# A change to a kernel

A Trainium2 kernel in raw Bass. Each change is traced through the code before it is run; then its result is given, and at the end why.

## The inputs

From the reference program:

~~~python
D_MODEL = 1024
BATCH = 1
SEQ = 256
DEPTH = 1
N_META = 16
CONV_DIM = 512
CONV_WIDTH = 31
N_HEADS = 8
QK_NOPE_DIM = 64
QK_ROPE_DIM = 32
QK_HEAD_DIM = QK_NOPE_DIM + QK_ROPE_DIM
V_HEAD_DIM = 64
Q_LORA_RANK = 256
KV_LORA_RANK = 128
ROPE_THETA = 10000.0
Q_BLOCK = 128
N_BRANCHES = 2
N_EXPERTS = 32
TOP_K = 4
D_FF = 1024
SWIGLU_LIMIT = 7.0
SWIGLU_ALPHA = 1.702
MOE_BLOCK = 256
NORM_EPS = 1e-6
NEG_INF = -1e30
COLS_CONV = 2 * CONV_DIM
COLS_Q = Q_LORA_RANK
COLS_KV = KV_LORA_RANK + QK_ROPE_DIM
COLS_GATE = N_BRANCHES * D_MODEL
IN_COLS = COLS_CONV + COLS_Q + COLS_KV + COLS_GATE
SPLITS = (COLS_CONV, COLS_CONV + COLS_Q, COLS_CONV + COLS_Q + COLS_KV)
kernel_name = 'hybrid_meta_conv_mla_moe_layer'
_drawn_inputs = setup_inputs
def setup_inputs(seed: int = 0) -> dict:
    key = jax.random.key(seed)
    ks = jax.random.split(key, 32)
    f32 = jnp.float32
    def w(k, shape, fan_in):
        return jax.random.normal(k, shape, f32) * (fan_in ** -0.5)
    def gain(k, shape):
        return 1.0 + 0.02 * jax.random.normal(k, shape, f32)
    def bias(k, shape, s=0.02):
        return s * jax.random.normal(k, shape, f32)
    Dp = DEPTH
    return {
        'x': jax.random.normal(ks[0], (BATCH, SEQ, D_MODEL), f32),
        'meta_tokens': jax.random.normal(ks[1], (N_META, D_MODEL), f32),
        'attn_norm_w': gain(ks[2], (Dp, D_MODEL)),
        'w_in': w(ks[3], (Dp, D_MODEL, IN_COLS), D_MODEL),
        'conv_dw_w': w(ks[4], (Dp, CONV_WIDTH, CONV_DIM), CONV_WIDTH),
        'conv_dw_b': bias(ks[5], (Dp, CONV_DIM)),
        'conv_ln_w': gain(ks[6], (Dp, CONV_DIM)),
        'conv_ln_b': bias(ks[7], (Dp, CONV_DIM)),
        'conv_pw2_w': w(ks[8], (Dp, CONV_DIM, D_MODEL), CONV_DIM),
        'q_a_norm_w': gain(ks[9], (Dp, Q_LORA_RANK)),
        'w_q_b': w(ks[10], (Dp, Q_LORA_RANK, N_HEADS * QK_HEAD_DIM), Q_LORA_RANK),
        'kv_a_norm_w': gain(ks[11], (Dp, KV_LORA_RANK)),
        'w_kv_b': w(ks[12], (Dp, KV_LORA_RANK, N_HEADS * (QK_NOPE_DIM + V_HEAD_DIM)), KV_LORA_RANK),
        'q_norm_w': gain(ks[13], (Dp, QK_HEAD_DIM)),
        'k_norm_w': gain(ks[14], (Dp, QK_HEAD_DIM)),
        'w_o_mla': w(ks[15], (Dp, N_HEADS * V_HEAD_DIM, D_MODEL), N_HEADS * V_HEAD_DIM),
        'gate_b': bias(ks[16], (Dp, COLS_GATE)),
        'w_out': w(ks[17], (Dp, D_MODEL, D_MODEL), D_MODEL),
        'ffn_norm_w': gain(ks[18], (Dp, D_MODEL)),
        'router_w': w(ks[19], (Dp, D_MODEL, N_EXPERTS), D_MODEL),
        'router_b': bias(ks[20], (Dp, N_EXPERTS), 0.01),
        'w_gate_up': w(ks[21], (Dp, N_EXPERTS, D_MODEL, 2 * D_FF), D_MODEL),
        'b_gate_up': bias(ks[22], (Dp, N_EXPERTS, 2 * D_FF)),
        'w_down': w(ks[23], (Dp, N_EXPERTS, D_FF, D_MODEL), D_FF),
        'b_down': bias(ks[24], (Dp, N_EXPERTS, D_MODEL)),
    }
def setup_inputs(seed=0):
    import zlib
    import numpy as np
    out = dict(_drawn_inputs(seed))
    spreads = {}
    factors = {'kv_a_norm_w': 3.008,
     'q_norm_w': 4.393,
     'k_norm_w': 3.296,
     'gate_b': 3.162,
     'b_gate_up': 5.309,
     'b_down': 6.093}
    for name, (base, spread) in spreads.items():
        noise = np.random.default_rng([zlib.crc32(name.encode()), seed]).standard_normal(out[name].shape)
        drawn = base * np.exp(spread * noise) if base else spread * noise
        out[name] = __import__('jax').numpy.asarray(drawn.astype(out[name].dtype))
    for name, factor in factors.items():
        out[name] = (out[name] * factor).astype(out[name].dtype)
    return out
~~~

## The kernel

This version passes the check below. Parts that the changes do not touch are left out, as marked.

~~~python
from contextlib import ExitStack
import numpy as np
import concourse.bass as bass
from concourse import mybir
F32 = mybir.dt.float32
BF16 = mybir.dt.bfloat16
I32 = mybir.dt.int32
U32 = mybir.dt.uint32
ALU = mybir.AluOpType
ACT = mybir.ActivationFunctionType
AX_X = mybir.AxisListType.X
P = 128
D = 1024
KD = D // P
SEQ = 256
META = 16
L = SEQ + META
CONV = 512
CT = CONV // P
TAPS = 31
PAD = TAPS - 1 - META
H = 8
NOPE, ROPE, VD = 64, 32, 64
# ... lines 24 to 29 left out
E = 32
# ... lines 31 to 33 left out
EXTRA = SEQ * TOPK // SLOTS
GC, GR = 4, 2
DC, DR = 2, 4
# ... lines 37 to 40 left out
C_ID, C_ONE, C_TRI, C_MASK, C_IOTA, C_RK, C_RQ, C_SEL, C_END = 0, 128, 256, 384, 656, 912, 1008, 1072, 1104
R_ATTN, R_DWB, R_LNW, R_LNB, R_QA, R_KVA, R_GB, R_FFN, R_END = 0, 8, 12, 16, 20, 22, 23, 39, 47
def constants():
# ... lines 44 to 47 left out
    c[:, C_MASK + 144:C_MASK + 272] = np.triu(np.full((P, P), NEG), 1)
# ... lines 49 to 51 left out
    inv = np.float32(10000.0) ** (-np.arange(half, dtype=np.float32) / np.float32(half))
    for col, first in [(C_RK, 0), (C_RK + 32, 128), (C_RK + 64, 256), (C_RQ, META), (C_RQ + 32, META + 128)]:
        ang = (first + np.arange(P)).astype(np.float32)[:, None] * inv[None, :].astype(np.float32)
        c[:, col:col + half] = np.cos(ang)
# ... lines 56 to 69 stand in the diff
    order += [(("kvb", t, c), "v_ready", 2 * t + c + 1) for t in range(3) for c in range(2)]
    order += [("kpet", "kraw_ready", 1)] + conv(2)
    order += [(("qb", t, c), "qraw_ready", 2 * t + c + 1) for t in range(2) for c in range(2)] + conv(3)
    order += [(("kt", t, c), "kT_ready", 2 * t + c + 1) for t in range(3) for c in range(2 if t < 2 else 1)]
    order += [(("qt", t, c), "qT_ready", 2 * t + c + 1) for t in range(2) for c in range(2)]
    for i, (job, release, value) in enumerate(order):
        add(job, (6 + i) % 8, release, value)
    for s in range(2 * H):
        add(("gate", s), 2 + s % 2, "gT_ready", s + 1)
        add(("s", s), 4 + s % 2, "max_ready", s + 1)
        add(("pt", s), 6 + s % 2, "probT_ready", s + 1)
        if s % 4 == 0:
            add(("ot", s // 4), s // 4 % 2, "oT_ready", s // 4 + 1)
# ... lines 83 to 101 left out
    return plan, turns
def layer(nc, a, out):
    plan, turns = bank_plan()
    ctx = ExitStack()
    with ctx:
        named = {}
        def sem(name):
            named[name] = ctx.enter_context(nc.semaphore(name))
            return named[name]
        GU, DN, W = 16384, 8192, 12248
        arena = ctx.enter_context(nc.sbuf_tensor("arena", [P, 2 * GU + DN + W], F32))
        psum = ctx.enter_context(nc.psum_tensor("psum", [P, 8, 512], F32))
        def words(at, n):
            return arena[:, at:at + n]
        def grid(at, x, y):
            return words(at, x * y).rearrange("p (x y) -> p x y", x=x)
        A0, B0, D0, W0 = 0, GU, 2 * GU, 2 * GU + DN
        gu = [[grid((A0, B0)[i] + 4096 * c, GR, 2 * FF) for c in range(GC)] for i in range(2)]
        dn = [grid(D0 + 4096 * h, DR, D) for h in range(DC)]
        RING = 6
        win = [grid(A0 + 2048 * s, KD, 256) for s in range(RING)]
        at = A0 + 2048 * RING
        hnT = grid(at, KD, L); at += KD * L
        qnT = grid(at, 2, SEQ); at += 2 * SEQ
        ckvn = words(at, L); at += L
        sqq = grid(at, 2, SEQ); at += 2 * SEQ
        sqk = words(at, L); at += L
        kpeT = words(at, L)
        wo = grid(D0, 4, D)
        pw2 = grid(D0 + 4096, 4, D)
        xpos = grid(B0, 3, D)
        junk = words(B0 + 4096, D)
        head_sq = [words(B0, 3 * H * HD), words(B0 + 3 * H * HD, 2 * H * HD)]
        gT = grid(B0, 16, SEQ)
        mixT = grid(B0 + 4096, KD, SEQ)
        hc = grid(B0 + 6144, CT, PAD + L)
        sqc = grid(B0 + 6144, CT, SEQ)
        half_mix = grid(B0 + 6144, 2, SEQ)
        rsb = words(B0 + 7296, L)
        rsb2 = words(B0 + 7296 + L, SEQ)
        h1 = grid(B0, 2, D)
        xn = grid(B0 + 2048, 2, D)
        rest = words(B0 + 6144, D)
        hT = [grid(B0 + 7168, KD, P), grid(B0 + 4096, KD, P)]
        at = B0 + 8192
        q = grid(at, 2, H * HD); at += 2 * H * HD
        kk = grid(at, 3, H * HD); at += 3 * H * HD
        v = grid(at, 3, H * VD); at += 3 * H * VD
        wqb = grid(at, 2, H * HD); at += 2 * H * HD
        wkvb = words(at, H * 128)
        rows = grid(B0 + 8192, 2, P)
        wout = grid(B0 + 8192, KD, D)
        const = words(W0, C_END)
        at = W0 + C_END
        par = words(at, R_END); at += R_END
        dw = words(at, TAPS * CT); at += TAPS * CT
# ... lines 158 to 173 stand in the diff
        wp = [grid(at + 256 * i, 2, P) for i in range(2)]; at += 512
        ph = [words(at + 64 * i, 64).bitcast(BF16).rearrange("p (t s) -> p t s", t=2) for i in range(2)]; at += 128
        pick = [words(at + 64 * i, 64) for i in range(2)]; at += 128
        xe = [grid(at + 1024 * i, KD, SLOTS) for i in range(2)]
        sT = [grid(at + 1024 * i + 512, 2, P) for i in range(2)]
        bdown = words(at + 1024, D); at += 2048
        fnw = words(at, D)
        rwt = grid(at + D, KD, E)
        tk = words(at + D + 512, 512)
        router_bias = tk[:, 384:384 + E]
        gateT = tk[:, 128:384]
        g_s = words(at, 512); at += 512
        sg = words(at, 512)
        aT = grid(at, 4, P); at += 512
        a_s = words(at, 512); at += 512
        y_s = words(at, 512); at += 512
        assert at <= W0 + W
        ov_s = words(at, 320)
        assert at + 320 <= W0 + W
        ysb = grid(A0, 4, 512)
        ident, ones = const[:, C_ID:C_ID + P], const[:, C_ONE:C_ONE + P]
# ... lines 195 to 204 left out
        hsq, warm, tables = cols(111, 16), cols(127, 1), cols(368, 16)
        qscale, qnscale = cols(320, 16), cols(336, 16)
        rankp, gate, maskt = (cols(i, 64).rearrange("p (t e) -> p t e", t=2) for i in (128, 192, 256))
        ovf = cols(320, 16)
# ... lines 209 to 215 stand in the diff
        in_wout, in_res, in_router, in_bias = sem("in_wout"), sem("in_res"), sem("in_router"), sem("in_bias")
# ... lines 217 to 223 stand in the diff
                     "lncent_ready lnsq_ready lnvar_ready lnroot_ready lny_ready silu_ready ymix_ready mix_ready "
                     "h1_ready h1ss_ready h1var_ready h1root_ready xn_ready hT_ready hi_ready rest_ready "
                     "mid_ready split_ready wout_used router_ready logits_ready top_ready exp4_ready mask_ready rank_ready "
                     "cnt_ready gate_ready gateT_ready overflow_ready gu_done dn_done built gathered "
                     "xe_ready turned sT_ready g_ready a_step sg_ready act_ready aT_done aT_ready y_ready scattered "
                     "fin_act fin_dve stored").split():
            sem(name)
        S = type("Semaphores", (), named)
        block = ctx.enter_context(nc.Block())
        TR = [P, P, META]
        pieces = ["kv", "q"] + [("c", j) for j in range(CT)] + [("g", j) for j in range(8)]
        win_parts = {"kv": [(0, COL_KV, KVL + ROPE)], "q": [(0, COL_Q, QL)]}
        win_parts.update({("c", j): [(0, P * j, P), (P, CONV + P * j, P)] for j in range(CT)})
        win_parts.update({("g", j): [(0, COL_G + 256 * j, 256)] for j in range(8)})
        piece_at = {name: (i % RING, 16 * sum(len(win_parts[pieces[k]]) for k in range(i % RING, i + 1, RING)))
                    for i, name in enumerate(pieces)}
        piece_used = {"kv": (S.kpe_ready, 1), "q": (S.squares, 2)}
        piece_used.update({("c", j): (S.csig_ready, j + 1) for j in range(CT)})
# ... lines 242 to 244 left out
        def span(t):
            return META + P * (t + 1)
# ... lines 247 to 249 left out
        def _(sp):
            sp.dma_start(xpos[0:META, 2, :], x[2 * P - META:SEQ, :]).then_inc(in_x[2], 16)
            sp.dma_start(xpos[0:META, 0, :], a["meta_tokens"]).then_inc(in_x[0], 16)
            sp.dma_start(xpos[META:P, 0, :], x[0:P - META, :]).then_inc(in_x[0], 16)
            sp.dma_start(xpos[:, 1, :], x[P - META:2 * P - META, :]).then_inc(in_x[1], 16)
            def load_win(i):
# ... lines 256 to 258 left out
                src = w_in.rearrange("(k p) c -> p k c", p=P)
                for to, frm, n in win_parts[name]:
                    sp.dma_start(win[slot][:, :, to:to + n], src[:, :, frm:frm + n]).then_inc(in_win[slot], 16)
            for i in range(2):
                load_win(i)
            sp.dma_start(const[:, P:C_END], a["const"][:, P:C_END]).then_inc(in_const, 16)
            for i in range(2, 4):
                load_win(i)
            sp.dma_start(wkvb, a["w_kv_b"][0]).then_inc(in_wkvb, 16)
            sp.dma_start(wqb, a["w_q_b"][0].rearrange("(k p) c -> p k c", p=P)).then_inc(in_wqb, 16)
            for i in range(4, 10):
# ... lines 270 to 276 stand in the diff
                src = weights_gu[e:e + 1] if isinstance(e, int) else weights_gu[bass.ds(e, 1)]
                src = src[:, c * GR * P:(c + 1) * GR * P, :].rearrange("a (p j) f -> p (a j) f", j=GR)
                sp.dma_start(gu[i][c], src).then_inc(in_gu[i][c], 16)
            def load_dn(e, h):
                src = weights_dn[e:e + 1] if isinstance(e, int) else weights_dn[bass.ds(e, 1)]
                src = src[:, h * DR * P:(h + 1) * DR * P, :].rearrange("a (p j) f -> p (a j) f", j=DR)
                sp.dma_start(dn[h], src).then_inc(in_dn[h], 16)
            def load_last():
                src = weights_dn[E - 1, DR * P:2 * DR * P, :].rearrange("(p j) f -> p j f", j=DR)
                for j in range(DR):
                    sp.dma_start(dn[1][:, j, :], src[:, j, :]).then_inc(in_last[j], 16)
            sp.wait_ge(*piece_used["g", 3])
            load_gu(0, 0, 1)
# ... lines 290 to 296 stand in the diff
            sp.dma_start(rwt, a["router_w"][0].rearrange("(k p) e -> p k e", p=P)).then_inc(in_router, 16)
            sp.dma_start(router_bias, a["router_b"][0].partition_broadcast(P)).then_inc(in_router, 16)
            for c in (0, 3):
# ... lines 300 to 355 left out
        def _(pool):
            nc.gpsimd.memset(small, 1.0).then_inc(S.cols_clear, 1)
            pool.wait_ge(S.cols_clear, 1)
            nc.gpsimd.memset(eps, EPS).then_inc(S.cols_clear, 1)
            with nc.allow_non_contiguous_dma(reason="one value a partition"):
                for to, src in [(knc, "k_norm_w"), (qnc, "q_norm_w")]:
                    pool.dma_start(to[0:NOPE, :], a[src][0, 0:NOPE].rearrange("(p a) -> p a", a=1)
                                   ).then_inc(in_cols, 16)
            for to, src in [(knr, "k_norm_w"), (qnr, "q_norm_w")]:
                pool.dma_start(to, a[src][0, NOPE:HD].partition_broadcast(P)
                               ).then_inc(in_cols, 16)
# ... lines 367 to 372 stand in the diff
                               ).then_inc(in_bias, 16)
            pool.wait_ge(S.ymix_ready, 4)
            pool.dma_start(bdown[0:E, :], a["b_down"][0]).then_inc(in_bias, 16)
        @block.tensor
        def _(pe):
            mm = nc.tensor.matmul
            def fill(job):
                bank, turn, _ = plan[job]
                if turn:
                    release, value = plan[turns[bank][turn - 1]][2]
                    pe.wait_ge(named[release], value)
                return psum[:, bank, :]
# ... lines 385 to 395 stand in the diff
                pe.wait_ge(S.xs_ready, i + 1)
                b = fill(job)
                for k in range(4 if t < 2 else 8):
                    kt = 4 * c + k
# ... lines 400 to 406 stand in the diff
                for k in range(KD):
                    last = mm(b, win[slot][:, k, c0:c0 + m], hnT[:, k, n0:n0 + n], start=(k == 0),
                              stop=(k == KD - 1))
                return last
            filled("ckv", project(fill("ckv")[:, 0:L], "kv", 0, P, 0, L))
            b = fill("kpe")
            for k in range(KD):
                g = k % 4
                last = mm(b[ROPE * g:ROPE * (g + 1), 0:L], win[piece_at["kv"][0]][:, k, P:P + ROPE], hnT[:, k, :],
                          start=(k < 4), stop=(k >= 4))
            filled("kpe", last)
            b = fill("q")
            for j in range(2):
                last = project(b[:, j * SEQ:(j + 1) * SEQ], "q", P * j, P, META, SEQ)
            filled("q", last)
            def conv_tile(j):
                filled(("ca", j), project(fill(("ca", j))[:, 0:L], ("c", j), 0, P, 0, L))
                filled(("cg", j), project(fill(("cg", j))[:, 0:L], ("c", j), P, P, 0, L))
            conv_tile(0)
            pe.wait_ge(in_const, 16)
            pe.wait_ge(S.squares, 1)
            filled("ssk", mm(fill("ssk")[:, 0:L], ones, sqk, start=True, stop=True))
            pe.wait_ge(S.squares, 2)
            b = fill("ssq")[:, 0:SEQ]
            for j in range(2):
                last = mm(b, ones, sqq[:, j, :], start=(j == 0), stop=(j == 1))
            filled("ssq", last)
# ... lines 434 to 436 left out
            for t in range(3):
                for c in range(2):
                    filled(("kvb", t, c), mm(fill(("kvb", t, c))[0:TR[t], :], ckvn[:, t * P:t * P + TR[t]],
                                             wkvb[:, c * 512:(c + 1) * 512], start=True, stop=True))
            pe.wait_ge(S.kpe_ready, 1)
            b = fill("kpet")
            for t in range(3):
                last = mm(b[0:TR[t], t * ROPE:(t + 1) * ROPE], kpeT[:, t * P:t * P + TR[t]], sel, start=True, stop=True)
            filled("kpet", last)
# ... lines 446 to 448 left out
            for t in range(2):
                for c in range(2):
                    b = fill(("qb", t, c))[:, 0:384]
                    for k in range(2):
                        last = mm(b, qnT[:, k, t * P:(t + 1) * P], wqb[:, k, c * 384:(c + 1) * 384],
                                  start=(k == 0), stop=(k == 1))
                    filled(("qb", t, c), last)
            conv_tile(3)
            pe.wait_ge(S.k_ready, 1)
            for t in range(3):
                r = TR[t]
                for c in range(2 if t < 2 else 1):
                    b = fill(("kt", t, c))
                    for i in range(4 if t < 2 else 8):
                        h = 4 * c + i
                        last = nc.tensor.transpose(b[0:HD, r * i:r * (i + 1)], kk[0:r, t, h * HD:(h + 1) * HD],
                                                   ident[0:r, 0:r])
                    filled(("kt", t, c), last)
            pe.wait_ge(S.q_ready, 1)
            for t in range(2):
                for c in range(2):
                    b = fill(("qt", t, c))
                    for i in range(4):
                        h = 4 * c + i
                        last = nc.tensor.transpose(b[0:HD, P * i:P * (i + 1)], q[:, t, h * HD:(h + 1) * HD], ident)
                    filled(("qt", t, c), last)
            def scores(s):
                h, t = s // 2, s % 2
                filled(("s", s), mm(fill(("s", s))[:, 0:span(t)], qT[0:HD, h, t * P:(t + 1) * P],
                                    kT[0:HD, h, 0:span(t)], start=True, stop=True))
            def gate_tile(s, first, last):
                b = fill(("gate", s)) if first == 0 else psum[:, plan["gate", s][0], :]
                slot, value = piece_at["g", s // 2]
                pe.wait_ge(in_win[slot], value)
                for k in range(first, last):
                    ins = mm(b[:, 0:SEQ], win[slot][:, k, P * (s % 2):P * (s % 2) + P], hnT[:, k, META:META + SEQ],
                             start=(k == 0), stop=(k == KD - 1))
# ... lines 486 to 492 stand in the diff
            gate_tile(0, 0, KD)
# ... lines 494 to 530 stand in the diff
                    m = 2 * job[1] + i
                    for k in range(4):
                        last = mm(b[:, i * SEQ:(i + 1) * SEQ], w[:, k, m * P:(m + 1) * P], act_t[:, k, :],
                                  start=(k == 0), stop=(k == 3))
                filled(job, last)
# ... lines 536 to 538 left out
            pe.wait_ge(S.conv_step, CT * TAPS)
            b = fill("lnmu")[:, 0:SEQ]
            for j in range(CT):
                last = mm(b, ones, acc[:, j, :], start=(j == 0), stop=(j == CT - 1))
            filled("lnmu", last)
            for j in range(1, 4):
                if j == 2:
                    pe.wait_ge(S.lnsq_ready, 1)
                    b = fill("lnvar")[:, 0:SEQ]
                    for c in range(CT):
                        last = mm(b, ones, sqc[:, c, :], start=(c == 0), stop=(c == CT - 1))
# ... lines 550 to 555 stand in the diff
                mixer(("yc", j), pw2, acc)
            pe.wait_ge(in_wout, 16)
            def total(t, c):
                return psum[:, 2 * t + c, :]
            def project_out(t, first, last):
                for k in range(first, last):
                    pe.wait_ge(S.mix_ready, k // 2 + 1)
                    for c in range(2):
                        ins = mm(total(t, c), mixT[:, k, t * P:(t + 1) * P], wout[:, k, c * 512:(c + 1) * 512],
                                 start=False, stop=False, skip_group_check=True)
                        if k == KD - 1:
                            filled(("ho", t, c), ins)
                    if t == 1 and k in (1, 3, 5):
                        ins.then_inc(S.wout_used, 1)
            def turn_state(t):
                for c in range(2):
                    pe.wait_ge(S.h1_ready, 2 * t + c + 1)
                    b = fill(("ht", t, c))
                    for k in range(4):
                        kt = 4 * c + k
                        last = nc.tensor.transpose(b[:, k * P:(k + 1) * P], h1[:, t, kt * P:(kt + 1) * P], ident)
                    filled(("ht", t, c), last)
            def router(t):
                pe.wait_ge(S.router_ready, 1)
                b = fill(("lg", t))[:, 0:E]
                for k in range(KD):
                    if k % 4 == 0:
                        pe.wait_ge(S.hT_ready, 2 * t + k // 4 + 1)
                    last = mm(b, hT[t][:, k, :], rwt[:, k, :], start=(k == 0), stop=(k == KD - 1))
                filled(("lg", t), last)
            project_out(0, 0, KD)
# ... lines 587 to 590 left out
            project_out(1, 4, KD)
            pe.wait_ge(S.mask_ready, 1)
            b, count_bank = fill("rank"), fill("cnt")
            mm(b[:, 0:E], tri, maskt[:, 0, :], start=True, stop=True)
            mm(b[:, E:2 * E], ones, maskt[:, 0, :], start=True, stop=False)
            mm(count_bank[:, 0:E], ones, maskt[:, 0, :], start=True, stop=False)
# ... lines 597 to 599 left out
            filled("rank", mm(b[:, E:2 * E], tri, maskt[:, 1, :], start=False, stop=True))
            filled("cnt", mm(count_bank[:, 0:E], ones, maskt[:, 1, :], start=False, stop=True))
            def free(bank):
                release, value = plan[turns[bank][-1]][2]
                pe.wait_ge(named[release], value)
            def down_biases():
# ... lines 606 to 609 left out
                for t in range(2):
                    for c in range(2):
                        mm(total(t, c), gateT[0:E, t * P:(t + 1) * P], bdown[0:E, c * 512:(c + 1) * 512],
                           start=False, stop=False, skip_group_check=True)
            G, U, X, Y = (psum[:, bank, :] for bank in range(4, 8))
# ... lines 615 to 624 left out
            def turn(n, i):
# ... lines 626 to 628 left out
                last.then_inc(S.turned, 1)
# ... lines 630 to 657 left out
            def down(n, loads, in_pieces=False):
                pe.wait_ge(S.aT_ready, n + 1)
                for h in range(DC):
                    if h == 0 or not in_pieces:
                        pe.wait_ge(in_dn[h], loads[h])
                    for j in range(DR):
                        if h and in_pieces:
                            pe.wait_ge(in_last[j], 16)
                        for c in range(2):
                            last = mm(Y[64 * c:64 * c + 64, :], aT[:, j, 64 * h:64 * h + 64],
# ... lines 668 to 670 left out
            def scatter(n, i):
                pe.wait_ge(S.y_ready, n + 1)
                for t in range(2):
                    for c in range(2):
                        last = mm(total(t, c), sT[i][64 * c:64 * c + 64, t, :], y_s[64 * c:64 * c + 64, :],
                                  start=False, stop=False, skip_group_check=True)
# ... lines 677 to 690 left out
            b = fill("gt")
            for t in range(2):
                last = nc.tensor.transpose(b[0:E, t * P:(t + 1) * P], gate[:, t, :], ident)
            filled("gt", last)
# ... lines 695 to 721 left out
        def _(act):
            f = nc.scalar.activation
            def full(job):
                bank, turn, _ = plan[job]
                act.wait_ge(bank_full[bank], turn + 1)
                return psum[:, bank, :]
            spare = [0]
# ... lines 729 to 738 stand in the diff
                              ).then_inc(in_rows, 16)
            act.dma_start(rows[0:TAPS * CT, 1, :], a["conv_dw_w"][0].rearrange("j (c p) -> (j c) p", p=P)
                          ).then_inc(in_rows, 16)
            for i, t in enumerate((2, 0, 1)):
                act.wait_ge(in_x[t], 32 if t == 0 else 16)
                r = TR[t]
# ... lines 745 to 752 stand in the diff
            f(sqk, b[:, 0:L], ACT.Square).then_inc(S.squares, 1)
            nc.scalar.copy(kpeT, full("kpe")[:, 0:L]).then_inc(S.kpe_ready, 1)
            b = full("q").rearrange("p (j n) -> p j n", j=2)
            nc.scalar.copy(qnT, b)
            f(sqq, b, ACT.Square).then_inc(S.squares, 1)
            def conv_gate(j):
                if j >= 2:
                    act.wait_ge(S.convin_ready, j - 1)
                f(sig[:, j % 2, :], full(("cg", j))[:, 0:L], ACT.Sigmoid).then_inc(S.csig_ready, 1)
            conv_gate(0)
            act.wait_ge(S.lvar_ready, 1)
            f(rsb, rsb, ACT.Sqrt).then_inc(S.lroot_ready, 1)
# ... lines 765 to 771 stand in the diff
                    kv_heads = kk[0:TR[t], t, :].rearrange("p (h d) -> p h d", h=H)[:, 4 * c:4 * c + 4, :]
                    v_heads = v[0:TR[t], t, :].rearrange("p (h d) -> p h d", h=H)[:, 4 * c:4 * c + 4, :]
                    nc.scalar.copy(kv_heads[:, :, 0:NOPE], b[:, :, 0:NOPE])
                    nc.scalar.copy(v_heads, b[:, :, NOPE:NOPE + VD]).then_inc(S.v_ready, 1)
            b = full("kpet")
            for t in range(3):
                kv_heads = kk[0:TR[t], t, :].rearrange("p (h d) -> p h d", h=H)
                last = nc.scalar.copy(kv_heads[:, :, NOPE:HD], b[0:TR[t], t * ROPE:(t + 1) * ROPE].unsqueeze(1)
                                      .to_broadcast([TR[t], H, ROPE]))
# ... lines 781 to 786 left out
            for t in range(2):
                for c in range(2):
                    nc.scalar.copy(q[:, t, c * 384:(c + 1) * 384], full(("qb", t, c))[:, 0:384]
# ... lines 790 to 793 left out
            act.wait_ge(in_cols, 64)
            for t in range(3):
                r = TR[t]
                for c in range(2 if t < 2 else 1):
                    n = 4 if t < 2 else 8
                    b = full(("kt", t, c))[0:HD, 0:n * r].rearrange("p (h j) -> p h j", h=n)
                    f(kT[0:HD, 4 * c:4 * c + n, t * P:t * P + r], b, ACT.Copy, scale=knc[0:HD, :]
# ... lines 801 to 803 left out
            def heads_out(j):
                nc.scalar.copy(oT[:, j, :], full(("ot", j))[:, 0:SEQ]).then_inc(S.oT_ready, 1)
            def gate_out(s):
                f(gT[:, s, :], full(("gate", s))[:, 0:SEQ], ACT.Identity, bias=par[:, R_GB + s:R_GB + s + 1]
                  ).then_inc(S.gT_ready, 1)
            gate_out(0)
            for s in range(2 * H):
                h, t = s // 2, s % 2
                act.wait_ge(S.max_ready, s + 1)
                f(prob[:, t, 0:span(t)], sm[:, t, 0:span(t)], ACT.Exp, bias=nmx[:, t:t + 1],
# ... lines 814 to 826 stand in the diff
            act.wait_ge(S.lncent_ready, 1)
            f(sqc, acc, ACT.Square).then_inc(S.lnsq_ready, 1)
            f(gT[:, 0:8, :], gT[:, 0:8, :], ACT.Sigmoid).then_inc(S.gates_ready, 1)
# ... lines 830 to 832 left out
            for j in range(CT):
                last = f(acc[:, j, :], acc[:, j, :], ACT.Silu, bias=par[:, R_LNB + j:R_LNB + j + 1],
                         scale=par[:, R_LNW + j:R_LNW + j + 1])
            last.then_inc(S.silu_ready, 1)
            for t in range(2):
# ... lines 838 to 842 left out
                nc.scalar.copy(xn3[:, t, 0, :].rearrange("p (c j q) -> p c j q", c=GC, j=GR), row_order(xn[:, t, :])
# ... lines 844 to 849 left out
                nc.scalar.copy(xn3[:, t, 1, :], rest).then_inc(S.mid_ready, 1)
                if t == 0:
                    load_table(ACT.Sqrt)
            X, Y = psum[:, 6, :], psum[:, 7, :]
            def rows_out(n, i):
                act.wait_ge(S.gathered, n + 1)
                nc.scalar.copy(xe[i], X.rearrange("p (k s) -> p k s", k=KD)).then_inc(S.xe_ready, 1)
            def turned_out(n, i):
                act.wait_ge(S.turned, n + 1)
                nc.scalar.copy(sT[i], X[:, 0:2 * P].rearrange("p (t s) -> p t s", t=2)).then_inc(S.sT_ready, 1)
            def sigmoid(n):
                act.wait_ge(S.g_ready, n + 1)
                f(sg, g_s, ACT.Sigmoid, scale=ALPHA).then_inc(S.sg_ready, 1)
            def act_out(n):
                act.wait_ge(S.aT_done, n + 1)
                nc.scalar.copy(aT, Y.rearrange("p (c s) -> p c s", c=4)).then_inc(S.aT_ready, 1)
            def result_out(n):
                act.wait_ge(S.dn_done, DC * n + DC)
                nc.scalar.copy(y_s, Y).then_inc(S.y_ready, 1)
# ... lines 869 to 877 left out
            nc.scalar.copy(gateT[0:E, :], full("gt")[0:E, 0:SEQ]).then_inc(S.gateT_ready, 1)
# ... lines 879 to 899 left out
            for i in range(2):
                nc.scalar.copy(ysb[:, i, :], psum[:, i, :]).then_inc(S.fin_act, 1)
        @block.vector
        def _(dve):
# ... lines 904 to 909 left out
            def full(job):
                bank, turn, _ = plan[job]
                dve.wait_ge(bank_full[bank], turn + 1)
                return psum[:, bank, :]
            def scaled(i, t):
                dve.wait_ge(S.xroot_ready, i + 1)
                link(nc.vector.reciprocal(rsx[:, t:t + 1], rsx[:, t:t + 1]))
                r, parts = TR[t], 1 if t == 2 else 2
# ... lines 918 to 937 stand in the diff
                tt(hc[:, j, PAD:], b[:, 0:L], sig[:, j % 2, :], ALU.mult).then_inc(S.convin_ready, 1)
            taps = [(2 * pair + i, k) for pair in range(CT // 2) for k in range(TAPS) for i in range(2)]
            tap = iter(enumerate(taps))
            def conv_taps(n):
                for _ in range(n):
# ... lines 943 to 945 left out
                    w = dw[:, k * CT + j:k * CT + j + 1]
                    if k == 0:
                        dve.wait_ge(S.convin_ready, j + 1)
                        ins = ts(acc[:, j, :], hc[:, j, 0:SEQ], w, par[:, R_DWB + j:R_DWB + j + 1], ALU.mult, ALU.add)
                    else:
                        dve.wait_ge(S.conv_step, at - 1)
                        ins = stt(acc[:, j, :], hc[:, j, k:k + SEQ], w, acc[:, j, :], ALU.mult, ALU.add)
                    ins.then_inc(S.conv_step, 1)
            dve.wait_ge(S.pads_clear, 1)
            conv_in(0)
            ts(rsb, full("ssk")[:, 0:L], 1.0 / KVL, EPS, ALU.mult, ALU.add).then_inc(S.lvar_ready, 1)
            ts(rsb2, full("ssq")[:, 0:SEQ], 1.0 / QL, EPS, ALU.mult, ALU.add).then_inc(S.lvar_ready, 1)
            dve.wait_ge(S.lroot_ready, 1)
            link(nc.vector.reciprocal(rsb, rsb))
            stt(ckvn, ckvn, par[:, R_KVA:R_KVA + 1], rsb, ALU.mult, ALU.mult).then_inc(S.lat_ready, 1)
            dve.wait_ge(S.lroot_ready, 2)
            link(nc.vector.reciprocal(rsb2, rsb2))
            for j in range(2):
                last = stt(qnT[:, j, :], qnT[:, j, :], par[:, R_QA + j:R_QA + j + 1], rsb2, ALU.mult, ALU.mult)
# ... lines 965 to 968 left out
            dve.wait_ge(in_cols, 64)
            dve.wait_ge(in_const, 16)
            def rotary(y, tiles, nr, rope, sq_ready):
                n, half = tiles * H, ROPE // 2
# ... lines 973 to 976 left out
                w4 = weighted.rearrange("p (t h d) -> p t h d", t=tiles, h=H)
                y4 = y.rearrange("p t (h d) -> p t h d", d=HD)
                angles = const[:, rope:rope + ROPE * tiles].rearrange("p (t c) -> p t c", t=tiles)
                cos = angles[:, :, 0:half].unsqueeze(2).to_broadcast([P, tiles, H, half])
                sin = angles[:, :, half:ROPE].unsqueeze(2).to_broadcast([P, tiles, H, half])
                part = [tmp[:, (2 + i) * n * half:(3 + i) * n * half].rearrange("p (t h d) -> p t h d", t=tiles, h=H)
# ... lines 983 to 1000 left out
            tt(k_heads, k_heads, hs.unsqueeze(2).to_broadcast([P, 3 * H, HD]), ALU.mult).then_inc(S.k_ready, 1)
            dve.wait_ge(S.qraw_ready, 4)
            rotary(q, 2, qnr, C_RQ, S.qsq_ready).then_inc(S.q_ready, 1)
# ... lines 1004 to 1014 left out
            for s in range(2 * H):
                h, t = s // 2, s % 2
                b = full(("s", s))
                first = C_MASK + (P if t == 0 else 0)
# ... lines 1019 to 1031 left out
            dve.wait_ge(S.conv_step, CT * TAPS)
# ... lines 1033 to 1040 left out
            ts(rsb2, full("lnvar")[:, 0:SEQ], 1.0 / CONV, EPS, ALU.mult, ALU.add).then_inc(S.lnvar_ready, 1)
            dve.wait_ge(S.lnroot_ready, 1)
            link(nc.vector.reciprocal(rsb2, rsb2))
            tt(acc, acc, rsb2.unsqueeze(1).to_broadcast([P, CT, SEQ]), ALU.mult).then_inc(S.lny_ready, 1)
# ... lines 1045 to 1068 left out
            for t in range(2):
# ... lines 1070 to 1077 left out
                ts(ssh[:, t:t + 1], ssh[:, t:t + 1], 1.0 / D, EPS, ALU.mult, ALU.add).then_inc(S.h1var_ready, 1)
# ... lines 1079 to 1135 left out
            nc.vector.tensor_copy(counts, full("cnt")[:, 0:E]).then_inc(S.cnt_ready, 1)
# ... lines 1137 to 1173 left out
            for i in range(2):
                nc.vector.tensor_copy(ysb[:, 2 + i, :], psum[:, 2 + i, :]).then_inc(S.fin_dve, 1)
# ... lines 1176 to 1190 left out
~~~

## The check

Each version is built for the chip and then run in the instruction-level simulator with its race detector on. The run must end, and the outputs must be finite and agree with the reference within bounds. A version can fail by a data race, a semaphore race, a deadlock, NaN or inf, wrong values, a read of memory that it has not written, or a refusal by the build. The simulator fills memory that was never written with NaN and refuses most reads of bytes that still belong to an earlier tile.

## Change 1, to the kernel above

~~~diff
--- before.py
+++ after.py
@@ -56,14 +56,17 @@
         c[:, col + half:col + 2 * half] = np.sin(ang)
     return c
 HN = [("hn", 2, 0), ("hn", 0, 0), ("hn", 0, 1), ("hn", 1, 0), ("hn", 1, 1)]
+HN_ACT = ("hn", 0, 1)
+HN_DVE = [job for job in HN if job != HN_ACT]
 def bank_plan():
     plan, turns = {}, [[] for _ in range(8)]
     def add(job, bank, release, value):
         plan[job] = (bank, len(turns[bank]), (release, value))
         turns[bank].append(job)
-    add("par", 0, "par_ready", 1)
+    add("pa", 0, "pa_ready", 1)
     for i, job in enumerate(HN):
-        add(job, 1 + i, "hn_ready", i + 1)
+        add(job, 1 + i, "hn_act" if job == HN_ACT else "hn_ready", 1 if job == HN_ACT else HN_DVE.index(job) + 1)
+    add("par", 6, "par_ready", 1)
     order = [("ckv", "squares", 1), ("kpe", "kpe_ready", 1), ("q", "squares", 2)]
     conv = lambda j: [(("ca", j), "convin_ready", j + 1), (("cg", j), "csig_ready", j + 1)]
     order += conv(0) + [("ssk", "lvar_ready", 1), ("ssq", "lvar_ready", 2)] + conv(1)
@@ -158,16 +161,16 @@
         small = words(at, 384); at += 384
         WB = at
         acc = grid(at, CT, SEQ); at += CT * SEQ
-        xres = [words(at, D), words(W0 + W - D, D)]
+        xres = [words(at, D), words(at + D, D)]
         qT = grid(at, H, SEQ); at += H * SEQ
         kT = grid(at, H, L); at += H * L
         oT = grid(at, 4, SEQ); at += 4 * SEQ
         sig = grid(at, 2, L); at += 2 * L
         tmp = words(at, 2304)
-        prob = grid(at, 2, L)
-        probT = grid(at + 2 * L, 2, 384)
-        sm = grid(at + 2 * L + 768, 2, L); at += 2304
-        assert at <= W0 + W - D
+        prob = grid(at, 2, L); at += 2 * L
+        sm = grid(at, 2, L); at += 2 * L
+        probT = words(at, 4 * 5 * P).rearrange("p (b h k) -> p b h k", b=2, h=2); at += 4 * 5 * P
+        assert at <= W0 + W
         at = WB
         xn3 = words(at, 3072).bitcast(BF16).rearrange("p (t s d) -> p t s d", t=2, s=3); at += 3072
         biasgu = words(at, FF); at += FF
@@ -209,7 +212,7 @@
         ove, ovb = cols(336, 16).bitcast(I32), cols(352, 16).bitcast(I32)
         bank_full = [sem(f"bank_full{b}") for b in range(8)]
         dve_step, act_step, pool_step = sem("dve_step"), sem("act_step"), sem("pool_step")
-        in_ident, in_const, in_rows, in_cols = sem("in_ident"), sem("in_const"), sem("in_rows"), sem("in_cols")
+        in_ident, in_const, in_attn, in_rows, in_cols = (sem(n) for n in ("in_ident", "in_const", "in_attn", "in_rows", "in_cols"))
         in_x = [sem(f"in_x{t}") for t in range(3)]
         in_win = [sem(f"in_win{s}") for s in range(RING)]
         in_wqb, in_wkvb, in_wo, in_pw2 = sem("in_wqb"), sem("in_wkvb"), sem("in_wo"), sem("in_pw2")
@@ -217,7 +220,7 @@
         in_gu = [[sem(f"in_gu{i}_{c}") for c in range(GC)] for i in range(2)]
         in_dn = [sem(f"in_dn{h}") for h in range(DC)]
         in_last = [sem(f"in_last{j}") for j in range(DR)]
-        for name in ("cols_clear pads_clear par_ready xss_ready xroot_ready xs_ready hn_ready "
+        for name in ("cols_clear pads_clear zero_clear pa_ready par_ready hn_act xss_ready xroot_ready xs_ready hn_ready "
                      "squares kpe_ready lvar_ready lroot_ready lat_ready csig_ready convin_ready v_ready "
                      "kraw_ready qraw_ready ksq_ready qsq_ready khvar_ready khroot_ready qhvar_ready qhroot_ready k_ready q_ready "
                      "kT_ready qT_ready max_ready exp_ready prob_ready probT_ready gT_ready gates_ready oT_ready conv_step "
@@ -270,7 +273,6 @@
                 load_win(i)
             sp.dma_start(wo, a["w_o_mla"][0].rearrange("(k p) c -> p k c", p=P)).then_inc(in_wo, 16)
             sp.dma_start(pw2, a["conv_pw2_w"][0].rearrange("(k p) c -> p k c", p=P)).then_inc(in_pw2, 16)
-            sp.dma_start(xres[1], x[P:2 * P, :]).then_inc(in_res, 16)
             for i in range(10, len(pieces)):
                 load_win(i)
             def load_gu(e, i, c):
@@ -290,7 +292,8 @@
             sp.wait_ge(*piece_used["g", 5])
             load_gu(0, 0, 2)
             sp.wait_ge(S.oT_ready, 4)
-            sp.dma_start(xres[0], x[0:P, :]).then_inc(in_res, 16)
+            for t in range(2):
+                sp.dma_start(xres[t], x[t * P:(t + 1) * P, :]).then_inc(in_res, 16)
             sp.dma_start(wout, a["w_out"][0].rearrange("(k p) c -> p k c", p=P)).then_inc(in_wout, 16)
             sp.dma_start(fnw, a["ffn_norm_w"][0].partition_broadcast(P)
                          ).then_inc(in_router, 16)
@@ -367,6 +370,9 @@
             nc.gpsimd.memset(hc[:, :, 0:PAD], 0.0).then_inc(S.pads_clear, 1)
             pool.wait_ge(S.par_ready, 1)
             nc.gpsimd.memset(kk[:, 2, :], 0.0).then_inc(S.pads_clear, 1)
+            nc.gpsimd.memset(v[:, 2, :], 0.0).then_inc(S.pads_clear, 1)
+            pool.wait_ge(S.q_ready, 1)
+            nc.gpsimd.memset(probT[:, :, :, 0:2 * P], 0.0).then_inc(S.zero_clear, 1)
             pool.wait_ge(S.oT_ready, 4)
             for o in range(2):
                 pool.dma_start(biasgu[E * o:E * (o + 1), :], a["b_gate_up"][0][:, FF * o:FF * (o + 1)]
@@ -385,11 +391,8 @@
             def filled(job, ins):
                 ins.then_inc(bank_full[plan[job][0]], 1)
             pe.wait_ge(in_ident, 16)
-            pe.wait_ge(in_rows, 16 * 9)
-            b = fill("par")
-            nc.tensor.transpose(b[:, 0:R_END], rows[0:R_END, 0, :], ident[0:R_END, 0:R_END])
-            filled("par", nc.tensor.transpose(b[:, 128:128 + TAPS * CT], rows[0:TAPS * CT, 1, :],
-                                              ident[0:TAPS * CT, 0:TAPS * CT]))
+            pe.wait_ge(in_attn, 16)
+            filled("pa", nc.tensor.transpose(fill("pa")[:, 0:KD], rows[R_ATTN:R_ATTN + KD, 0, :], ident[0:KD, 0:KD]))
             for i, job in enumerate(HN):
                 _, t, c = job
                 r = TR[t]
@@ -400,7 +403,13 @@
                     last = nc.tensor.transpose(b[:, r * k:r * (k + 1)], xpos[0:r, t, kt * P:(kt + 1) * P],
                                                ident[0:r, 0:r])
                 filled(job, last)
-            pe.wait_ge(S.hn_ready, 5)
+            pe.wait_ge(in_rows, 16 * 8)
+            b = fill("par")
+            nc.tensor.transpose(b[:, 0:R_END], rows[0:R_END, 0, :], ident[0:R_END, 0:R_END])
+            filled("par", nc.tensor.transpose(b[:, 128:128 + TAPS * CT], rows[0:TAPS * CT, 1, :],
+                                              ident[0:TAPS * CT, 0:TAPS * CT]))
+            pe.wait_ge(S.hn_ready, 4)
+            pe.wait_ge(S.hn_act, 1)
             def project(b, piece, c0, m, n0, n):
                 slot, value = piece_at[piece]
                 pe.wait_ge(in_win[slot], value)
@@ -486,7 +495,7 @@
                 if last == KD:
                     filled(("gate", s), ins)
             def residual(t):
-                pe.wait_ge(in_res, 32 - 16 * t)
+                pe.wait_ge(in_res, 32)
                 for c in range(2):
                     mm(fill(("ho", t, c)), ident, xres[t][:, c * 512:(c + 1) * 512], start=True, stop=False,
                        skip_group_check=True)
@@ -494,37 +503,33 @@
             pe.wait_ge(S.kT_ready, 5)
             pe.wait_ge(S.qT_ready, 4)
             scores(0)
-            def values(s):
+            def values(p):
+                b = fill(("ot", p))
+                pe.wait_ge(S.probT_ready, 4 * p + 4)
+                for tile, cols_from, first in ((0, 3 * P, 0), (1, P, 0), (2, 0, P)):
+                    for i in range(2):
+                        h = 2 * p + i
+                        last = mm(b[VD * i:VD * (i + 1), first:SEQ], v[:, tile, h * VD:(h + 1) * VD],
+                                  probT[:, p % 2, i, cols_from:cols_from + SEQ - first],
+                                  start=(tile == 0), stop=(tile == 2), skip_group_check=True)
+                filled(("ot", p), last)
+            for s in range(2 * H):
                 h, t = s // 2, s % 2
-                if s % 4 == 0:
-                    fill(("ot", s // 4))
-                b = psum[64 * (h % 2):64 * (h % 2) + VD, plan[("ot", s // 4)][0], t * P:(t + 1) * P]
-                pe.wait_ge(S.probT_ready, s + 1)
-                tiles = key_tiles(t)
-                for i, (c0, n) in enumerate(tiles):
-                    last = mm(b, v[0:n, c0 // P, h * VD:(h + 1) * VD], probT[0:n, s % 2, i * P:(i + 1) * P],
-                              start=(i == 0), stop=(i == len(tiles) - 1))
-                if s % 4 == 3:
-                    filled(("ot", s // 4), last)
-            def key_tiles(t):
-                return [(c0, min(P, span(t) - c0)) for c0 in range(0, span(t), P)]
-            for s in range(2 * H):
+                between = s % 4 == 0 and s > 0
                 if s + 1 < 2 * H:
-                    gate_tile(s + 1, 0, 2)
-                if s:
-                    values(s - 1)
-                if s + 1 < 2 * H:
-                    gate_tile(s + 1, 2, KD)
-                else:
-                    residual(1)
+                    gate_tile(s + 1, 0, 4 if between else KD)
+                if between:
+                    values(s // 4 - 1)
+                    gate_tile(s + 1, 4, KD)
                 pe.wait_ge(S.prob_ready, s + 1)
                 b = fill(("pt", s))
-                for i, (c0, n) in enumerate(key_tiles(s % 2)):
-                    last = nc.tensor.transpose(b[0:n, i * P:(i + 1) * P], prob[:, s % 2, c0:c0 + n], ident)
+                for i, tile in enumerate((0, 1) if t == 0 else (1, 0, 2)):
+                    n = min(P, span(t) - tile * P)
+                    last = nc.tensor.transpose(b[0:n, i * P:(i + 1) * P], prob[:, t, tile * P:tile * P + n], ident)
                 filled(("pt", s), last)
                 if s + 1 < 2 * H:
                     scores(s + 1)
-            values(2 * H - 1)
+            values(H // 2 - 1)
             def mixer(job, w, act_t):
                 b = fill(job)
                 for i in range(2):
@@ -550,6 +555,7 @@
                     filled("lnvar", last)
                 mixer(("ym", j), wo, oT)
             residual(0)
+            residual(1)
             pe.wait_ge(in_pw2, 16)
             pe.wait_ge(S.silu_ready, 1)
             for j in range(4):
@@ -729,10 +735,12 @@
             def load_table(func):
                 f(tables[:, spare[0]:spare[0] + 1], warm, func)
                 spare[0] += 1
+            act.dma_start(rows[R_ATTN:R_ATTN + KD, 0, :], a["attn_norm_w"][0].rearrange("(r c) -> r c", c=P)
+                          ).then_inc(in_attn, 16)
             act.dma_start(ident, a["const"][:, C_ID:C_ID + P]).then_inc(in_ident, 16)
             act.wait_ge(S.cols_clear, 2)
             load_table(ACT.Sqrt)
-            for src, row, n in [("attn_norm_w", R_ATTN, 8), ("conv_dw_b", R_DWB, 4), ("conv_ln_w", R_LNW, 4),
+            for src, row, n in [("conv_dw_b", R_DWB, 4), ("conv_ln_w", R_LNW, 4),
                                 ("conv_ln_b", R_LNB, 4), ("q_a_norm_w", R_QA, 2), ("kv_a_norm_w", R_KVA, 1),
                                 ("gate_b", R_GB, 16), ("ffn_norm_w", R_FFN, 8)]:
                 act.dma_start(rows[row:row + n, 0, :], a[src][0].rearrange("(r c) -> r c", c=P)
@@ -745,8 +753,15 @@
                 f(junk[0:r, :], xpos[0:r, t, :], ACT.Square, accum_out=ssx[0:r, t:t + 1]).then_inc(S.xss_ready, 1)
                 act.wait_ge(S.xss_ready, i + 1)
                 f(rsx[:, t:t + 1], ssx[:, t:t + 1], ACT.Sqrt, scale=1.0 / D, bias=eps).then_inc(S.xroot_ready, 1)
+            act.wait_ge(S.pa_ready, 1)
+            _, t, c = HN_ACT
+            b = full(HN_ACT).rearrange("p (k j) -> p k j", k=4)
+            for k in range(4):
+                last = f(hnT[:, 4 * c + k, t * P:(t + 1) * P], b[:, k, :], ACT.Copy,
+                         scale=par[:, R_ATTN + 4 * c + k:R_ATTN + 4 * c + k + 1])
+            last.then_inc(S.hn_act, 1)
             b = full("par")
-            nc.scalar.copy(par, b[:, 0:R_END])
+            nc.scalar.copy(par[:, R_DWB:R_END], b[:, R_DWB:R_END])
             nc.scalar.copy(dw, b[:, 128:128 + TAPS * CT]).then_inc(S.par_ready, 1)
             b = full("ckv")
             nc.scalar.copy(ckvn, b[:, 0:L])
@@ -765,7 +780,7 @@
             act.wait_ge(S.lvar_ready, 2)
             f(rsb2, rsb2, ACT.Sqrt).then_inc(S.lroot_ready, 1)
             conv_gate(1)
-            act.wait_ge(S.pads_clear, 2)
+            act.wait_ge(S.pads_clear, 3)
             for t in range(3):
                 for c in range(2):
                     b = full(("kvb", t, c))[0:TR[t], :].rearrange("p (h d) -> p h d", h=4)
@@ -814,13 +829,18 @@
                   scale=qscale[:, t * H + h:t * H + h + 1], accum_out=psm[:, t:t + 1]).then_inc(S.exp_ready, 1)
                 if s + 1 < 2 * H:
                     gate_out(s + 1)
-                if s and s % 4 == 0:
+                if s % 4 == 1 and s > 4:
                     heads_out(s // 4 - 1)
                 b = full(("pt", s))
-                n = span(t) // P
-                nc.scalar.copy(probT[:, t, 0:n * P], b[:, 0:n * P])
-                nc.scalar.copy(probT[0:META, t, n * P:(n + 1) * P], b[0:META, n * P:(n + 1) * P]
-                               ).then_inc(S.probT_ready, 1)
+                turned = probT[:, s // 4 % 2, h % 2, :]
+                act.wait_ge(S.zero_clear, 1)
+                if t == 0:
+                    nc.scalar.copy(turned[:, 3 * P:4 * P], b[:, 0:P])
+                    nc.scalar.copy(turned[0:META, P:2 * P], b[0:META, P:2 * P]).then_inc(S.probT_ready, 1)
+                else:
+                    nc.scalar.copy(turned[:, 2 * P:].rearrange("p (o q) -> p o q", q=P)[:, 0::2, :],
+                                   b[:, 0:2 * P].rearrange("p (o q) -> p o q", q=P))
+                    nc.scalar.copy(turned[0:META, 0:P], b[0:META, 2 * P:3 * P]).then_inc(S.probT_ready, 1)
             heads_out(3)
             act.wait_ge(S.gT_ready, 2 * H)
             f(gT[:, 8:16, :], gT[:, 8:16, :], ACT.Sigmoid).then_inc(S.gates_ready, 1)
@@ -918,20 +938,21 @@
                 for c in range(parts):
                     part = xpos[0:r, t, c * D // parts:(c + 1) * D // parts]
                     ts(part, part, rsx[0:r, t:t + 1], None, ALU.mult).then_inc(S.xs_ready, 1)
-            def turned_in(i):
-                _, t, c = HN[i]
+            def turned_in(job):
+                _, t, c = job
                 n, r = 4 if t < 2 else 8, TR[t]
-                b = full(HN[i])[:, 0:n * r].rearrange("p (k j) -> p k j", k=n)
+                b = full(job)[:, 0:n * r].rearrange("p (k j) -> p k j", k=n)
                 w = par[:, R_ATTN + 4 * c:R_ATTN + 4 * c + n].unsqueeze(2).to_broadcast([P, n, r])
                 tt(hnT[:, 4 * c:4 * c + n, t * P:t * P + r], b, w, ALU.mult).then_inc(S.hn_ready, 1)
             scaled(0, 2)
+            nc.vector.tensor_copy(par[:, R_ATTN:R_ATTN + KD], full("pa")[:, 0:KD]).then_inc(S.pa_ready, 1)
             scaled(1, 0)
+            dve.wait_ge(S.pa_ready, 1)
+            turned_in(HN_DVE[0])
+            scaled(2, 1)
+            for job in HN_DVE[1:]:
+                turned_in(job)
             dve.wait_ge(S.par_ready, 1)
-            turned_in(0)
-            turned_in(1)
-            scaled(2, 1)
-            for i in range(2, 5):
-                turned_in(i)
             def conv_in(j):
                 b = full(("ca", j))
                 dve.wait_ge(S.csig_ready, j + 1)
~~~

### Trace

1. Hunks in order.
- `bank_plan`: new job "pa" in bank 0; ("hn",0,1) released by `hn_act`; "par" moves to bank 6.
- Layout: `xres[1]` moves; `prob`, `sm`, `probT` re-laid, `probT` now [P,2,2,640].
- New semaphores `in_attn`, `zero_clear`, `pa_ready`, `hn_act`.
- SP: both `xres` loads follow `oT_ready` 4.
- Pool: memsets of `v[:, 2, :]` and `probT[..., 0:256]`.
- PE: "pa" transpose first, "par" after the hn jobs, `in_rows` 128; `residual` waits `in_res` 32.
- PE: `values(p)` per head pair, new transpose order, `residual(1)` later.
- ACT: attn row on `in_attn`, one hn evacuation, partial `par` copy, `pads_clear` 3, new `probT` copies, `heads_out` moved.
- DVE: "pa" copy, four hn jobs.

2. Do the first bank turns name the right releases? Bank 0: "pa", then "q" ((6+2)%8), which waits `pa_ready` 1. Banks 1, 2, 4, 5 hold the DVE jobs with `hn_ready` 1, 2, 3, 4, matching the order `HN_DVE[0]`, then `HN_DVE[1:]`. Bank 3 is released by `hn_act` 1. Bank 6: "par" at turn 0, "ckv" at turn 1 waits `par_ready` 1. PE waits `hn_ready` 4 and `hn_act` 1 before reading `hnT`, which covers all five writers. The semaphores total 47 + 85 = 132, below the 256 on the core, of which some are reserved.

3. Is `par` written before each read? DVE writes `par[:, 0:8]` from `full("pa")`, increments `pa_ready`, and waits `dve.wait_ge(S.pa_ready, 1)` before `turned_in`. ACT waits `act.wait_ge(S.pa_ready, 1)` before using columns 4..7 as scale for `hnT[:, 4:8, 0:128]`. ACT writes only columns 8..46, and DVE waits `par_ready` 1 before the conv code. `in_rows` now gets 7 + 1 loads = 128, equal to `16 * 8`. Rows 0..7, read again by the "par" transpose, are covered by PE's earlier `in_attn` 16. A per-partition pointer scale with a PSUM input is a legal ACTIVATE form.

4. Can the start-up cycle? "pa" needs two DMAs only. DVE gives `xs_ready` 1, then the copy, then 2, 3, then `turned_in` of bank 1 (needs `xs_ready` 1), then 4, 5. ACT finishes all three roots before waiting on `pa_ready` and bank 3 (needs `xs_ready` 3). PE fills "par" without needing ACT, and ACT reaches `full("par")` after `hn_act`. Every wait points backwards.

5. Space, in words from W0. `WB` = 1104+47+124+384 = 1659; `acc` ends 2683, `qT` 4731, `kT` 6907, `oT` 7931, `sig` 8475, `prob` 9019, `sm` 9563, `probT` 12123. That is 48492 bytes against W = 48992 bytes, so the assert holds with 500 bytes spare. The arena size is unchanged.

6. `tmp` spans 8475..10779, and the zeroed pieces start at 9563, 10203, 10843, 11483, so the first two overlap it. Does the memset meet the rotary's use of `tmp`? Pool waits `pool.wait_ge(S.q_ready, 1)`, incremented by the instruction that the q rotary returns, which follows the k rotary in DVE's strict FIFO queue (the Trainium skill, "PSUM — Partial Sum Buffer"). Lines 983 to 1000 and 1004 to 1014 are left out; no printed line touches `tmp` after `q_ready`.

7. Column map of one `turned` (five blocks of 128).
- t=0, span 144: PE writes tile 0 (128 rows) to b[:, 0:128], tile 1 (16 rows) to b[0:16, 128:256]. ACT copies them to block 3 and to block 1, rows 0..15.
- t=1, span 272, order (1,0,2): n = 128, 128, 16. `[:, 0::2, :]` over blocks 2..4 selects blocks 2 and 4, which receive tile 1 and tile 0. Tile 2 goes to block 0, rows 0..15.
- `values`: tile 0 reads columns 384:640 = (t0, t1) of tile 0; tile 1 reads 128:384 = (t0, t1) of tile 1; tile 2 reads 0:128 into output 128:256, the t=1 queries.
Each product pairs the right keys and queries.

8. All matmuls now contract over 128 partitions; is anything unwritten read? Rows 16..127 of blocks 0 and 1 come from the memset of columns 0:256 in both buffers, and nothing printed overwrites them. ACT waits `zero_clear` 1 before its copies, and PE waits `probT_ready` after them. `v[:, 1]` is fully written. `v[16:, 2]` comes from the new memset, and ACT waits `pads_clear` 3, the full count, before writing `v[0:16, 2]`. That memset covers B0+13056..13568, clear of `rows` at B0+8192..8448. Zero times finite values adds zero.

9. Two groups are open in one bank: does the second `start` spoil the first? Head i=0 writes partitions 0..63, head i=1 partitions 64..127. The Trainium skill, "PSUM — Partial Sum Buffer", states that `first_mm` clears bits only in the quadrants written, so the groups are independent. Tile 0 sets the bits over columns 0:256, tile 1 adds there, and tile 2 adds on 128:256. All share one row tile, so its row-tile warning does not apply.

10. Loop by hand.
- s=0..3: ACT fills buffer 0, `probT_ready` 1..4.
- s=4: PE runs half of gate 5, `values(0)` (waits `probT_ready` 4, bank 0), then the rest of gate 5 in bank 3. ACT writes buffer 1.
- s=5: `heads_out(0)` waits on "ot" 0, filled at s=4; `oT_ready` 1.
- s=8: `values(1)` in bank 1. ACT rewrites buffer 0 after `full(("pt", 8))`. That transpose is issued after `values(0)`, and the Trainium skill, "TensorE: Matmul & The Clock Gate", has matmuls ending in program order, so the reads are finished.
- s=12: `values(2)` waits `oT_ready` 1 (s=5) and `probT_ready` 12; buffer 1 is rewritten after "pt" 12, behind `values(1)`.
- End: `values(3)` waits `oT_ready` 2 (s=9) and `probT_ready` 16; `heads_out(2)` at s=13 and `heads_out(3)` bring `oT_ready` to 4.
No wait depends on a later step.

11. `xres[0]` and `xres[1]` now fill `qT` (2683..4731). The loads wait `oT_ready` 4, after the last `scores`. Both residuals wait the full 32, so the shared semaphore is unambiguous. The removed `residual(1)` took its `in_res` 16 wait and the fills of banks 2 and 3 with it; these fills recur at the new place, still ahead of `project_out`. The plan of the later banks, lines 83 to 101, is left out. `xn3` overlays `xres`; its copies come after `h1` in the data flow, downstream of the residual matmuls, with their waits in omitted lines. `fnw` (8571..9595), `rwt` (9595..9851) and `router_bias` (10491..10523) overlay `prob`, `sm` and `probT`, and load after `oT_ready` 4, when `values(3)` is done.

12. No fault was found on the printed lines: counts, column maps, bank turns and space all agree. The riskiest new access is the Pool memset of `probT[:, :, :, 0:2 * P]` over `tmp`, closed by `pool.wait_ge(S.q_ready, 1)` on one side and `act.wait_ge(S.zero_clear, 1)` on the other. The version is expected to pass.

Verdict before the run: it passes the check (chance of passing: 85 in 100).

### Result

The version passed the check.

## Why change 1 passed

A near version failed with a semaphore race:

~~~text
SemaphoreRace: PE (I-1089) waits for semaphore $130 in_res >= 16, which can be met by SP (I-92) (incremented it to 16) and also by SP (I-93) (incremented it to 32): on hardware the wait may pass after either.
~~~

From that version to this one:

~~~diff
--- before.py
+++ after.py
@@ -496,5 +496,5 @@
                     filled(("gate", s), ins)
             def residual(t):
-                pe.wait_ge(in_res, 16 * t + 16)
+                pe.wait_ge(in_res, 32)
                 for c in range(2):
                     mm(fill(("ho", t, c)), ident, xres[t][:, c * 512:(c + 1) * 512], start=True, stop=False,
~~~

Change 1 issues both residual loads back to back after `sp.wait_ge(S.oT_ready, 4)`, each ending in `.then_inc(in_res, 16)`. With two DMAs in flight on one semaphore, only the sum 32 shows that both `xres` tiles have landed. `pe.wait_ge(in_res, 32)` waits for that sum before either residual matmul.

The near version waited `16 * t + 16`, which is 16 for `residual(0)`. The message names that wait: PE (I-1089) on `in_res >= 16`, met by SP (I-92) or SP (I-93), the increments to 16 and 32, which in the printed code come from the loads of `xres[0]` and `xres[1]`. The rule comes from the message. DMA completion is not FIFO per issuing engine, and a later DMA's engine completions can fill the count before the earlier DMA has landed. On a chip the matmul could then read stale `qT` bytes from `xres[0]` (not run).

The original kernel also waited for 16, through `32 - 16 * t` in `residual(1)`. There the second load followed `oT_ready` 4, which needed the last `values`, issued after `residual(1)`, so one DMA alone could supply that 16.

The trace in hindsight. Step 11 decided it: "Both residuals wait the full 32". Step 12 ranked the `probT` memset as riskiest, while the near run failed on `in_res`.

Step 4 is false in "PE fills "par" without needing ACT": that fill follows waits on `xs_ready` 5, which needs ACT's `xroot_ready` 3, and on `in_rows` 128 from DMAs that ACT issues. Both precede `hn_act`, so no cycle forms.

Step 6 (use of `tmp` after `q_ready`) and step 11 (later bank plan, waits of the `xn3` copies over `xres`) rested on left-out lines. The pass settles those doubts for the simulator only.

To carry over. When a change moves a DMA so that two loads on one semaphore are in flight together, check that every wait on that semaphore that counts either increment asks for the full sum of both increments, not for a per-load step of 16.
